# A change to a kernel

A Trainium2 kernel in Tile. Each change is traced through the code before it is run; then its result is given, and at the end why.

## The inputs

From the reference program:

~~~python
D_MODEL = 2048
BATCH = 1
SEQ = 512
DEPTH = 1
D_MIX = D_MODEL
N_MIXERS = 4
MIX_W = D_MIX // N_MIXERS
IN_COLS = 6 * MIX_W
S5_GROUP_CH = 16
S5_GROUPS = MIX_W // S5_GROUP_CH
S5_STATE = 64
CONV_WIDTH = 31
LRU_HEADS = 8
LRU_HEAD_DIM = MIX_W // LRU_HEADS
LRU_CONV_WIDTH = 4
LRU_C = 8.0
POOL_WINDOWS = (2, 4, 8, 16)
POOL_GROUP_W = MIX_W // len(POOL_WINDOWS)
FFN_DIM = 5504
FFN_CONV_WIDTH = 3
EPS = 1e-6
kernel_name = "hybrid_parallel_s5_conformer_rglru_pool"
_first_inputs = setup_inputs
_narrow_inputs = setup_inputs
~~~

The reference program's inputs, by name, type and shape:

~~~text
x: float32 [1, 512, 2048]
norm_mix_g: float32 [1, 2048]
w_in: float32 [1, 2048, 3072]
s5_lam_re: float32 [1, 32, 64]
s5_lam_im: float32 [1, 32, 64]
s5_log_step: float32 [1, 32]
s5_b_re: float32 [1, 32, 64, 16]
s5_b_im: float32 [1, 32, 64, 16]
s5_c_re: float32 [1, 32, 16, 64]
s5_c_im: float32 [1, 32, 16, 64]
s5_d: float32 [1, 512]
s5_w_glu: float32 [1, 512, 512]
s5_b_glu: float32 [1, 512]
cv_w_dw: float32 [1, 31, 512]
cv_b_dw: float32 [1, 512]
cv_ln_g: float32 [1, 512]
cv_ln_b: float32 [1, 512]
cv_w_pw: float32 [1, 512, 512]
cv_b_pw: float32 [1, 512]
lru_w_conv: float32 [1, 4, 512]
lru_b_conv: float32 [1, 512]
lru_w_r: float32 [1, 8, 64, 64]
lru_b_r: float32 [1, 512]
lru_w_i: float32 [1, 8, 64, 64]
lru_b_i: float32 [1, 512]
lru_lam: float32 [1, 512]
pool_w: float32 [1, 4, 128, 128]
pool_scale: float32 [1, 512]
w_out: float32 [1, 2048, 2048]
norm_ffn_g: float32 [1, 2048]
ffn_w_up: float32 [1, 2048, 11008]
ffn_w_dw: float32 [1, 3, 5504]
ffn_b_dw: float32 [1, 5504]
ffn_w_down: float32 [1, 5504, 2048]
norm_final_g: float32 [2048]
~~~

## The kernel

This version passes the check below. Parts that the changes do not touch are left out, as marked.

~~~python
import numpy as np
import concourse.bacc as _bacc
import concourse.bass as bass
import concourse.tile as tile
from concourse import mybir
from concourse.bass_utils import run_bass_kernel_spmd as _run
F32 = mybir.dt.float32
F32R = mybir.dt.float32r
I32 = mybir.dt.int32
AF = mybir.ActivationFunctionType
ALU = mybir.AluOpType
ADD, SUB, MUL = ALU.add, ALU.subtract, ALU.mult
P = 128
D = 2048
S = 512
KT = D // P
MW = 512
FFN = 5504
NF = FFN // P
EPS = 1e-6
CW = 31
PACK = [
# ... lines 23 to 27 left out
OFF = {}
# ... lines 29 to 32 left out
NPACK = _o
NS = 272
MAGIC = 12582912.0
HALF1 = 22
class Kernel:
    def __init__(self, tc, a, out):
        self.tc, self.nc, self.a, self.out = tc, tc.nc, a, out
        self.gens = []
    def prm(self, name, i=0, n=1):
        o, _ = OFF[name]
        return self.par[:, o + i:o + i + n]
    def tt(self, out, x, y, op, eng=None):
        (eng or self.nc.vector).tensor_tensor(out, x, y, op=op)
    def stt(self, out, x, s, y, op0, op1):
        self.nc.vector.scalar_tensor_tensor(out, x, s, y, op0=op0, op1=op1)
    def ts(self, out, x, s0, s1, op0, op1=None, eng=None):
        eng = eng or self.nc.vector
        if op1 is None:
            eng.tensor_scalar(out, x, s0, None, op0=op0)
        else:
            eng.tensor_scalar(out, x, s0, s1, op0=op0, op1=op1)
    def act(self, out, x, f, scale=1.0, bias=0.0):
        self.nc.scalar.activation(out, x, f, scale=scale, bias=bias)
    def tmp(self, tag, w=512, dt=F32, pool=None):
        self.nt += 1
        return (pool or self.tp).tile([P, w], dt, tag=tag, name=f"{tag}_{self.nt}")
    def at(self, i, dt=F32R):
        self.nt += 1
        return self.ap.tile([P, S], dt, tag=f"A{i}", name=f"A{i}_{self.nt}")
    def mt(self, i, dt=F32):
        self.nt += 1
        return self.mp.tile([P, S], dt, tag=f"M{i}", name=f"M{i}_{self.nt}")
    def pa(self, w=512):
        self.nt += 1
        return self.psA.tile([P, w], F32, tag="a", name=f"pa{self.nt}")
    def pb(self, w=512):
        self.nt += 1
        return self.psB.tile([P, w], F32, tag="b", name=f"pb{self.nt}")
    def mm(self, ps, l, r, start, stop):
        self.nc.tensor.matmul(ps, lhsT=l, rhs=r, start=start, stop=stop)
    def mm3(self, ps, lh, ll, rh, rl, start, stop):
        self.mm(ps, lh, rh, start, False)
        self.mm(ps, lh, rl, False, False)
        self.mm(ps, ll, rh, False, stop)
    def split_to(self, hi, lo, src, scale=None):
        if scale is None:
            self.nc.scalar.copy(hi, src)
            self.tt(lo, src, hi.bitcast(F32), SUB)
        else:
            self.act(hi, src, AF.Copy, scale=scale)
            self.stt(lo, src, scale, hi.bitcast(F32), MUL, SUB)
    def split(self, src, tag):
        hi, lo = self.tmp(tag + "h", dt=F32R), self.tmp(tag + "l", dt=F32R)
        self.split_to(hi, lo, src)
        return hi, lo
    def plan(self, srcs):
        self.srcs, self.staged, self.used = srcs, {}, 0
    def stage_upto(self, n):
        n = min(n, len(self.srcs))
        while len(self.staged) < n:
            i = len(self.staged)
            with self.tc.high_priority(self.hp):
                raw = self.wp.tile([P, 1024], F32, tag="raw", name=f"raw{i}")
                src = self.srcs[i]
                dst = raw if src.ndim == 2 else raw.rearrange("p (k c)->p k c", k=src.shape[1])
                hi = self.wp.tile([P, 1024], F32R, tag="hi", name=f"hi{i}")
                lo = self.wp.tile([P, 1024], F32R, tag="lo", name=f"lo{i}")
                if i == 0:
                    for k in range(2):
                        c = slice(512 * k, 512 * k + 512)
                        self.nc.sync.dma_start(raw[:, c], src[:, k])
                        self.split_to(hi[:, c], lo[:, c], raw[:, c])
                else:
                    self.nc.sync.dma_start(dst, src)
                    self.split_to(hi, lo, raw)
            self.staged[i] = (hi, lo)
    def chunk(self):
        self.stage_upto(self.used + 2)
        c = self.staged[self.used]
        self.used += 1
        return c
    def add(self, gen, weight):
        self.gens.append((gen, weight))
    def pump(self, budget):
        idle = 0
        while budget > 0 and self.gens and idle < len(self.gens):
            g, w = self.gens.pop(0)
            self.gens.append((g, w))
            try:
                for n in range(w):
                    cost = next(g)
                    if cost is None:
                        idle += 1
                        break
                    idle = 0
                    budget -= cost
            except StopIteration:
                self.gens.pop()
                idle = 0
    def finish(self, gen):
        self.gens = [(g, w) for g, w in self.gens if g is not gen]
        for _ in gen:
            pass
    def rstd_bc(self, acc, n, dst):
        nc = self.nc
        ps = self.pb()
        for t in range(4):
            self.mm(ps[:, t:t + 1], acc[:, t * P:(t + 1) * P], self.ones[:, 0:1], True, True)
        r = self.tmp("tiny", 16, pool=self.cp)
        v, s, y, w = r[:, 0:4], r[:, 4:8], r[:, 8:12], r[:, 12:16]
        self.ts(v, ps[:, 0:4], 1.0 / n, EPS, MUL, ADD)
        self.act(s, v, AF.Sqrt)
        nc.vector.reciprocal(y, s)
        self.tt(w, y, y, MUL)
        self.tt(w, w, v, MUL)
        self.ts(w, w, -0.5, 1.5, MUL, ADD)
        self.tt(y, y, w, MUL)
        ps2 = self.pb()
        for t in range(4):
            self.mm(ps2[:, t * P:(t + 1) * P], y[:, t:t + 1].broadcast_to([P, P]), self.prm("eye", 0, 128), True, True)
        nc.scalar.copy(dst, ps2)
    def exp_acc(self, out, x, k, r, t, d, ki):
        self.ts(k, x, 1.4426950408889634, MAGIC, MUL, ADD)
        yield 400
        self.ts(k, k, MAGIC, None, SUB)
        self.stt(r, k, -0.693359375, x, MUL, ADD)
        yield 800
        self.stt(r, k, 2.12194440e-4, r, MUL, ADD)
        self.act(t, r, AF.Tanh, scale=0.5)
        self.ts(d, t, -1.0, 1.0, MUL, ADD)
        yield 800
        self.nc.vector.reciprocal(d, d)
        yield 1900
        self.stt(out, t, 1.0, d, ADD, MUL)
        self.ts(k, k, 127.0, 0.0, ADD, ALU.max)
        yield 800
        self.ts(k, k, 255.0, 8388608.0, ALU.min, MUL)
        self.nc.vector.tensor_copy(ki, k)
        yield 800
        self.tt(out, out, ki.bitcast(F32), MUL)
        yield 400
    def s5_prep(self):
        nc, a = self.nc, self.a
        V = nc.vector
        with self.tc.tile_pool(name="prep", bufs=1) as pp:
            cnt = [0]
            def T(w=NS, dt=F32):
                cnt[0] += 1
                return pp.tile([P, w], dt, name=f"pr{cnt[0]}")
            self.BB = [self.mt(12 + e).rearrange("p (r c)->p r c", r=2) for e in range(2)]
            self.CC = [self.mt(14 + e).rearrange("p (r c)->p r c", r=2) for e in range(2)]
            lam = pp.tile([P, 3, NS], F32, name="lamp")
            nc.sync.dma_start(lam, a["s5_lam"])
            bch = pp.tile([P, 2, 256], F32, name="bch")
            nc.sync.dma_start(bch, a["s5_bch"])
            bst = pp.tile([P, 2, 256], F32, name="bst")
            nc.sync.dma_start(bst, a["s5_bst"])
            cst = pp.tile([P, 2, 256], F32, name="cst")
# ... lines 191 to 199 left out
            self.ts(k, th, 0.15915494309189535, MAGIC, MUL, ADD)
            self.ts(k, k, MAGIC, None, SUB)
            yield 800
            self.stt(th, k, -6.28125, th, MUL, ADD)
# ... lines 204 to 210 left out
            self.act(sh, th, AF.Sin, scale=0.5)
            em, ea, q2 = T(), T(), T()
            self.act(t, ar, AF.Tanh, scale=0.5)
            self.ts(d, t, -1.0, 1.0, MUL, ADD)
            yield 400
            V.reciprocal(d, d)
            yield 1900
            self.stt(em, t, 2.0, d, MUL, MUL)
            self.ts(ea, em, 1.0, None, ADD)
            yield 800
            self.stt(q2, sh, 2.0, sh, MUL, MUL)
# ... lines 222 to 260 left out
            def cmul(o_r, o_i, xr, xi, yr, yi, wa):
                self.tt(o_r, xr, yr, MUL, nc.gpsimd)
                self.tt(wa, xi, yi, MUL, nc.gpsimd)
                self.tt(o_r, o_r, wa, SUB, nc.gpsimd)
                self.tt(o_i, xr, yi, MUL, nc.gpsimd)
                self.tt(wa, xi, yr, MUL, nc.gpsimd)
                self.tt(o_i, o_i, wa, ADD, nc.gpsimd)
            wa = T(256)
            BB = self.BB
# ... lines 270 to 279 left out
            CC = self.CC
# ... lines 281 to 286 left out
            b32 = pp.tile([P, 2, 16, 32], F32, name="b32")
            c32 = pp.tile([P, 2, 2, 16, 32], F32, name="c32")
            nc.gpsimd.memset(b32, 0.0)
            nc.gpsimd.memset(c32, 0.0)
            for gp in range(2):
                h, c = slice(64 * gp, 64 * gp + 64), slice(16 * gp, 16 * gp + 16)
                nc.scalar.copy(b32[h, 0, :, c], br2[h])
                nc.scalar.copy(b32[h, 1, :, c], bi2[h])
                nc.scalar.copy(c32[h, 0, 0, :, c], v3(cst[:, 0])[h])
                nc.scalar.mul(c32[h, 0, 1, :, c], v3(cst[:, 1])[h], -1.0)
                nc.scalar.copy(c32[h, 1, 0, :, c], v3(CC[0][:, 0])[h])
                nc.scalar.copy(c32[h, 1, 1, :, c], cl[h])
            ps = self.pb()
            for m in range(2):
                for j in range(16):
                    q, jj = divmod(j, 4)
                    o = ps[32 * jj:32 * jj + 32, 128 * m + 32 * q:128 * m + 32 * q + 32]
                    self.mm(o, b32[:, 0, j], c32[:, m, 0, j], True, False)
                    self.mm(o, b32[:, 1, j], c32[:, m, 1, j], False, True)
            yield 10
            for jj in range(4):
                rows = slice(32 * jj, 32 * jj + 32)
                for m, t, o in ((0, 0, 0), (1, 0, 64), (0, 1, 64)):
                    c0 = o + 32 * (jj % 2)
                    src = ps[rows, 128 * m:128 * m + 128].rearrange("p (q c)->p q c", q=4)
                    dh, dl = (x[rows, :, t, c0:c0 + 32] for x in (self.Dh, self.Dl))
                    nc.scalar.copy(dh, src)
                    self.tt(dl, src, dh.bitcast(F32), SUB)
                yield 600
    def s5_main(self):
        nc = self.nc
        sp = self.s5p
        for q in range(4):
            u = self.mixed[q]
            uh = sp.tile([P, 2, 256], F32R, tag="uh", name=f"uh{q}")
            ul = sp.tile([P, 2, 256], F32R, tag="ul", name=f"ul{q}")
            u3 = u.rearrange("p (t i)->p t i", t=2)
            nc.scalar.copy(uh, u3)
            self.tt(ul, u3, uh.bitcast(F32), SUB)
            yield 600
            bh = sp.tile([P, 2, 2, 2, 64], F32R, tag="bh", name=f"bh{q}")
            bl = sp.tile([P, 2, 2, 2, 64], F32R, tag="bl", name=f"bl{q}")
            for e in range(2):
                for gp in range(2):
                    m = self.prm("mask", gp)
                    self.ts(bh[:, e, :, gp], self.BB[e][:, :, 64 * q:64 * q + 64], m, None, MUL)
                    self.stt(bl[:, e, :, gp], self.BB[e][:, :, 64 * q:64 * q + 64], m, bh[:, e, :, gp].bitcast(F32), MUL, SUB)
                yield 800
            X = sp.tile([P, 4, 2, 257], F32, tag="X", name=f"X{q}")
            nc.gpsimd.memset(X[:, :, :, 0:1], 0.0)
            for jj in range(4):
                rows = slice(32 * jj, 32 * jj + 32)
                ps = self.pb().rearrange("p (r i)->p r i", r=2)
                for ri in range(2):
                    for e in range(2):
                        l_h, l_l = bh[rows, e, ri], bl[rows, e, ri]
                        self.mm3(ps[:, ri], l_h, l_l, uh[rows, e], ul[rows, e], e == 0, e == 1)
                nc.scalar.copy(X[:, jj, :, 1:257], ps)
                yield 10
            for lev, dd, up in [(l, 1 << l, True) for l in range(8)] + [(l, 1 << l, False) for l in range(6, -1, -1)]:
                if up:
                    tgt, srcs = slice(2 * dd, 257, 2 * dd), slice(dd, 257 - dd, 2 * dd)
                    n = 128 // dd
                else:
                    tgt, srcs = slice(3 * dd, 257, 2 * dd), slice(2 * dd, 257 - dd, 2 * dd)
                    n = 128 // dd - 1
                if n >= 100:
                    for jj in range(4):
                        j = 4 * q + jj
                        Tg, Y = X[:, jj, :, tgt], X[:, jj, :, srcs]
                        w = lambda c: self.PW[:, lev, c, j:j + 1]
                        self.stt(Tg, Y, w(0), Tg, MUL, ADD)
                        self.stt(Tg[:, 0], Y[:, 1], w(1), Tg[:, 0], MUL, ADD)
# ... lines 360 to 374 left out
            for e in range(2):
                for gp in range(2):
                    hs = slice(64 * gp, 64 * gp + 64)
                    for par in range(2):
                        c0 = 64 * e + 32 * par + 16 * gp
                        s = self.CC[e][hs].rearrange("p r (q w t h)->p r q w t h", q=4, w=2, t=2)[:, :, q, :, par, :]
                        dh = cp[hs, 0].rearrange("p r (w t) c->p r w t c", t=2)[:, :, :, par, c0:c0 + 16]
                        dl = cp[hs, 1].rearrange("p r (w t) c->p r w t c", t=2)[:, :, :, par, c0:c0 + 16]
                        nc.gpsimd.tensor_copy(dh, s)
                        self.tt(dl, s, dh.bitcast(F32), SUB, nc.gpsimd)
            yield 10
            yq = self.tmp("bk1")
            for pair in range(2):
                ps = self.pb(256)
                r64 = slice(64 * pair, 64 * pair + 64)
                for t in range(2):
                    self.mm3(ps, self.Dh[r64, q, t], self.Dl[r64, q, t], uh[r64, t], ul[r64, t], t == 0, False)
                for par in range(2):
                    jj = 2 * pair + par
                    xh = sp.tile([P, 2, 256], F32R, tag="xh", name=f"xh{q}_{jj}")
                    xl = sp.tile([P, 2, 256], F32R, tag="xl", name=f"xl{q}_{jj}")
                    nc.scalar.copy(xh, X[:, jj, :, 0:256])
                    self.tt(xl, X[:, jj, :, 0:256], xh.bitcast(F32), SUB)
                    yield 610
                    for ri in range(2):
                        self.mm3(ps, cp[:, 0, ri, jj], cp[:, 1, ri, jj], xh[:, ri], xl[:, ri], False, par == 1 and ri == 1)
                yp = sp.tile([P, 256], F32, tag="yp", name=f"yp{q}_{pair}")
                nc.scalar.copy(yp, ps)
                for e in range(2):
                    nc.gpsimd.dma_start(yq[r64, 256 * e:256 * e + 256], yp[64 * e:64 * e + 64])
                yield 10
            y = self.tmp("bk2")
            self.stt(y.rearrange("p (i t)->p t i", t=2), u3, self.prm("s5_d", q), yq.rearrange("p (t i)->p t i", t=2), MUL, ADD)
            yield 663
            self.act(u, y, AF.Gelu_apprx_tanh)
            yield 10
        self.s5_done = True
    def square(self, ins):
        ps = [self.pb() for _ in range(4)]
        for k in range(4):
            if k % 2 == 0:
                wh, wl = self.chunk()
            xh, xl = ins(k)
            for o in range(4):
                c = slice((k % 2) * 512 + o * P, (k % 2) * 512 + o * P + P)
                self.mm3(ps[o], wh[:, c], wl[:, c], xh, xl, k == 0, k == 3)
        return ps
    def cv_in(self, c, pv, pg):
        hv, gg = self.tmp("cva"), self.tmp("cva")
        self.stt(hv, pv, 0.5, self.rstd, MUL, MUL)
        self.tt(gg, pg, self.rstd, MUL)
        self.act(gg, gg, AF.Tanh, scale=0.5)
        h = self.tmp("h")
        self.stt(h, gg, 1.0, hv, ADD, MUL)
        return (h,)
    def dwconv(self, acc, x, taps, name, c, bias):
        w = lambda d: self.prm(name, c * taps + taps - 1 - d)
        self.act(acc, x, AF.Identity, scale=w(0), bias=self.prm(bias, c))
        yield 10
        for d in range(1, taps):
            self.stt(acc[:, d:], x[:, 0:S - d], w(d), acc[:, d:], MUL, ADD)
            yield 663
    def cv_conv(self, c, h):
        acc = self.mt(4 + c)
        self.mixed[4 + c] = acc
        yield from self.dwconv(acc, h, CW, "cv_w", c, "cv_b")
    def cv_norm(self):
        nc = self.nc
        accs = self.mixed[4:8]
        s1 = self.tmp("cvb")
        self.tt(s1, accs[0], accs[1], ADD)
        for c in (2, 3):
            self.tt(s1, s1, accs[c], ADD)
            yield 600
        mu = self.pb()
        self.mm(mu, self.inv, s1, True, True)
        for c in range(4):
            self.tt(accs[c], accs[c], mu, SUB)
            yield 600
        s2 = self.tmp("cvb")
        nc.scalar.square(s2, accs[0])
        for c in range(1, 4):
            sq = self.tmp("cvc")
            nc.scalar.square(sq, accs[c])
            self.tt(s2, s2, sq, ADD)
            yield 600
        rs = self.tmp("cvb")
        self.rstd_bc(s2, MW, rs)
        yield 1000
        for c in range(4):
            t = self.tmp("cvc")
            self.tt(accs[c], accs[c], rs, MUL)
            g, b = self.half[:, 4 + c:5 + c], self.half[:, 8 + c:9 + c]
            self.act(t, accs[c], AF.Tanh, scale=g, bias=b)
# ... lines 469 to 471 left out
    def lru_in(self, c, px, pg):
        x, g = self.tmp("h"), self.mt(8 + c)
        self.tt(x, px, self.rstd, MUL)
        self.tt(g, pg, self.rstd, MUL)
        self.act(g, g, AF.Gelu_apprx_tanh)
        self.mixed[8 + c] = g
        return (x,)
    def lru(self, c, x):
        nc = self.nc
        raw = self.tmp("swr", 256)
# ... lines 482 to 486 left out
        xc = self.tmp("l_x")
        yield from self.dwconv(xc, x, 4, "lru_w", c, "lru_b")
        xh, xl = self.split(xc, "lx")
        yield 600
        pr, pi = self.pb(), self.pb()
        self.mm3(pr, wh[:, 0:P], wl[:, 0:P], xh, xl, True, True)
        self.mm3(pi, wh[:, P:], wl[:, P:], xh, xl, True, True)
        r, i, a, z = (self.tmp(t) for t in ("l_r", "l_i", "l_a", "l_z"))
        self.act(r, pr, AF.Tanh, scale=0.5, bias=self.half[:, 12 + c:13 + c])
        self.act(i, pi, AF.Tanh, scale=0.5, bias=self.half[:, 16 + c:17 + c])
        yield 10
# ... lines 498 to 501 left out
        for _ in range(2):
# ... lines 503 to 517 left out
    def pool_in(self, c, px):
        x = self.tmp("h")
        self.tt(x, px, self.rstd, MUL)
        return (x,)
# ... lines 522 to 538 left out
    def pool_out(self, c, hi, lo):
        raw = self.tmp("swr", 256)
        self.nc.gpsimd.dma_start(raw[:, 0:P], self.a["pool_w"][c])
        wh, wl = self.tmp("swh", 256, F32R), self.tmp("swl", 256, F32R)
        self.split_to(wh[:, 0:P], wl[:, 0:P], raw[:, 0:P])
        xh, xl = self.split(self.mixed[12 + c], "lx")
        ps = self.pb()
        self.mm3(ps, wh[:, 0:P], wl[:, 0:P], xh, xl, True, True)
        self.split_to(hi, lo, ps, self.prm("pool_s", c))
    def consts(self):
# ... lines 549 to 559 left out
        x, e, k, r, t, d, s, s2, p, m = v[:10]
# ... lines 561 to 571 left out
        for c in (13, 11, 9, 7, 5, 3, 1):
            self.tt(p, p, s2, MUL)
            self.ts(p, p, 1.0 / c, None, ADD)
            yield 300
        self.tt(p, p, s, MUL)
        self.stt(m, p, 2.0, m, MUL, ADD)
        self.ts(self.lc[:, 0:4], m, -4.0, None, MUL)
        self.ts(self.lc[:, 4:8], m, 2.0, None, MUL)
        yield 500
    def main(self):
        tc, nc, a = self.tc, self.nc, self.a
        self.nt = 0
        self.hp = 2000
        self.bud = 4000
        self.s5_done = False
        with (
            tc.manual_schedule(engines={mybir.EngineType.SP}),
            tc.tile_pool(name="cp", bufs=1) as cp,
            tc.tile_pool(name="ap", bufs=1) as ap,
            tc.tile_pool(name="mp", bufs=1) as mp,
            tc.tile_pool(name="wp", bufs=2) as wp,
            tc.tile_pool(name="psA", bufs=4, space=bass.MemoryType.PSUM) as psA,
            tc.tile_pool(name="psB", bufs=4, space=bass.MemoryType.PSUM) as psB,
        ):
# ... lines 596 to 617 left out
            self.par = cp.tile([P, NPACK], F32, name="par")
            self.ones = cp.tile([P, 1], F32, name="ones")
            nc.vector.memset(self.ones, 1.0)
            self.inv = cp.tile([P, P], F32, name="inv")
            nc.vector.memset(self.inv, 1.0 / MW)
            self.half = cp.tile([P, 20], F32, name="half")
            self.lc = cp.tile([P, 8], F32, name="lc")
            self.rstd = cp.tile([P, S], F32, name="rstd")
            self.mixed = [None] * 16
            with tc.tile_pool(name="s5k", bufs=1) as s5k:
                self.PW = s5k.tile([P, 8, 3, 16], F32, name="PW")
                self.Dh = s5k.tile([P, 4, 2, P], F32R, name="Dh")
                self.Dl = s5k.tile([P, 4, 2, P], F32R, name="Dl")
                nc.gpsimd.memset(self.Dh.bitcast(F32), 0.0)
                nc.gpsimd.memset(self.Dl.bitcast(F32), 0.0)
                self.mixers(s5k)
            self.tail()
    def xload(self, kt):
        nc = self.nc
        with self.tc.high_priority(self.hp):
            x = self.mt(kt)
            nc.sync.dma_start(x, self.a["xT"][:, kt])
            self.hh[kt], self.hl[kt] = self.at(kt), self.at(16 + kt)
            self.split_to(self.hh[kt], self.hl[kt], x, self.gmix[:, kt:kt + 1])
            if kt == 0:
                nc.scalar.square(self.acc, x)
            else:
                q = self.tmp("sq")
                nc.scalar.square(q, x)
                self.tt(self.acc, self.acc, q, ADD, nc.gpsimd)
    def proj_tile(self, budget):
        ps = self.pa()
        for h in range(2):
            wh, wl = self.chunk()
            for k in range(8):
                kt = 8 * h + k
                c = slice(k * P, k * P + P)
                self.mm3(ps, wh[:, c], wl[:, c], self.hh[kt], self.hl[kt], kt == 0, kt == 15)
            if h == 0:
                self.pump(budget)
        return ps
    def mixers(self, s5k):
        tc, nc = self.tc, self.nc
        self.hh, self.hl = [None] * 16, [None] * 16
        with tc.tile_pool(name="tp0", bufs=2) as tp0:
            self.tp = tp0
            self.gmix = tp0.tile([P, 16], F32, name="gmix")
            nc.sync.dma_start(self.gmix, self.a["g_mix"])
            self.acc = self.tmp("acc")
            ps = [self.pa() for _ in range(4)]
            self.stage_upto(1)
            for kt in (0, 1):
                self.xload(kt)
            prep = None
            for i in range(8):
                if i < 7:
# ... lines 674 to 676 left out
                if i == 2:
                    nc.sync.dma_start(self.par, self.a["par"])
                    prep = self.s5_prep()
                    self.add(prep, 1)
                wh, wl = self.chunk()
                for k, o in [(k, o) for k in range(2) for o in range(4)] if i < 7 else [(k, o) for o in range(4) for k in range(2)]:
                    kt = 2 * i + k
                    c = slice(k * S + o * P, k * S + o * P + P)
                    self.mm3(ps[o], wh[:, c], wl[:, c], self.hh[kt], self.hl[kt], kt == 0, kt == 15)
                if i == 5:
                    with tc.high_priority(self.hp):
                        self.rstd_bc(self.acc, D, self.rstd)
                self.pump(3500)
            for q in range(4):
                u = self.mt(q)
                self.mixed[q] = u
                v = lambda x: x.rearrange("p (i t)->p t i", t=2)
                self.tt(u.rearrange("p (t i)->p t i", t=2), v(ps[q]), v(self.rstd), MUL)
            first = self.proj_tile(self.bud)
            self.finish(prep)
        with (
            tc.tile_pool(name="tp", bufs=1) as tp,
            tc.tile_pool(name="tp2", bufs=2) as tp2,
            tc.tile_pool(name="tp4", bufs=4) as tp4,
            tc.tile_pool(name="s5p", bufs=1) as s5p,
        ):
            self.tp, self.s5p = tp, s5p
            many = {"cva": tp2, "cvb": tp2, "cvc": tp2, "h": tp4}
            base_tmp = self.tmp
            self.tmp = lambda tag, w=512, dt=F32, pool=None: base_tmp(tag, w, dt, pool or many.get(tag))
            self.Cpad = s5p.tile([P, 2, 2, 4, P], F32R, name="Cpad")
            nc.gpsimd.memset(self.Cpad.bitcast(F32), 0.0)
            s5, cv, lp = self.s5_main(), self.chain(0), self.chain(1)
            self.add(lp, 3)
            self.add(cv, 3)
            self.add(s5, 2)
            cst = self.consts()
            self.add(cst, 1)
            self.inbox, self.done = [[], []], [0, 0]
            for n in range(12):
                c = n % 4
                if n == 3:
                    self.finish(cst)
                fin, run = ((self.cv_in, self.cv_conv), (self.lru_in, self.lru), (self.pool_in, self.pool))[n // 4]
                ps = [first] if n == 0 else []
                ps += [self.proj_tile(self.bud) for _ in range((2 if n < 8 else 1) - len(ps))]
                self.until(n - 3)
                self.inbox[n >= 4].append((run, (c,) + fin(c, *ps)))
            self.until(12)
            self.out_proj(s5, cv)
            self.tmp = base_tmp
    def until(self, n):
        while self.done[0] < min(n, 4) or self.done[1] < n - 4:
            self.pump(500)
    def chain(self, i):
        while self.done[i] < (4, 8)[i]:
            if self.done[i] >= len(self.inbox[i]):
                yield None
                continue
            f, args = self.inbox[i][self.done[i]]
            yield from f(*args)
            self.done[i] += 1
        if i == 0:
            yield from self.cv_norm()
    def out_proj(self, s5, cv):
        tc, nc, a = self.tc, self.nc, self.a
        mh, ml = [None] * 16, [None] * 16
        for c in range(4):
            mh[8 + c], ml[8 + c] = self.at(c), self.at(4 + c)
            self.split_to(mh[8 + c], ml[8 + c], self.mixed[8 + c])
        self.x2 = [self.at(16 + d, F32) for d in range(16)]
        for d in range(16):
            nc.gpsimd.dma_start(self.x2[d], a["xT"][:, d])
        for c in range(4):
            mh[12 + c], ml[12 + c] = self.at(8 + c), self.at(12 + c)
            self.pool_out(c, mh[12 + c], ml[12 + c])
        def quad(q, order, budget):
            ps = [self.pa() for _ in range(4)]
            for n, k0 in enumerate(order):
                wh, wl = self.chunk()
                for k, o in [(k, o) for k in range(2) for o in range(4)] if n < 3 else [(k, o) for o in range(4) for k in range(2)]:
                    c = slice(k * S + o * P, k * S + o * P + P)
                    self.mm3(ps[o], wh[:, c], wl[:, c], mh[k0 + k], ml[k0 + k], n == 0 and k == 0, n == 3 and k == 1)
                self.pump(budget)
            return ps
        for q in range(4):
            ps = quad(q, (8, 10, 12, 14), self.bud)
            for o in range(4):
                self.tt(self.x2[4 * q + o], self.x2[4 * q + o], ps[o], ADD)
        self.finish(cv)
        def sin(base):
            def f(k):
                h, l = self.tmp("l_r" if k % 2 else "l_a", dt=F32R), self.tmp("l_i" if k % 2 else "l_z", dt=F32R)
                self.split_to(h, l, self.mixed[base + k])
                return h, l
            return f
        ps = self.square(sin(4))
        for c in range(4):
            self.act(self.mixed[4 + c], ps[c], AF.Identity, bias=self.prm("b_pw", c))
        self.finish(s5)
        ps = self.square(sin(0))
        for o in range(4):
            t = self.tmp("cva")
            self.act(t, ps[o], AF.Tanh, scale=0.5, bias=self.half[:, o:o + 1])
            self.stt(self.mixed[o], t, 1.0, self.mixed[o], ADD, MUL)
        for n, k in enumerate((4, 5, 6, 7, 0, 1, 2, 3)):
            mh[k], ml[k] = self.at(2 * n), self.at(2 * n + 1)
            self.split_to(mh[k], ml[k], self.mixed[k], 0.5 if k < 4 else None)
        self.quad = quad
    def tail(self):
        tc, nc, a = self.tc, self.nc, self.a
        self.gens = []
        with tc.tile_pool(name="bp", bufs=1) as bp, tc.tile_pool(name="fp", bufs=2) as fp:
            self.tp = fp
            h2, l2 = [], []
            acc = fp.tile([P, S], F32, tag="acc", name="acc2")
            for q in range(4):
                ps = self.quad(q, (4, 6, 0, 2), 0)
                for o in range(4):
                    d = 4 * q + o
                    x = self.x2[d]
                    self.tt(x, x, ps[o], ADD)
                    h2.append(bp.tile([P, S], F32R, name=f"h2_{d}"))
                    l2.append(bp.tile([P, S], F32R, name=f"l2_{d}"))
                    self.split_to(h2[d], l2[d], x, self.prm("g_ffn", d))
                    self.sumsq(acc, x, d == 0)
            rstd = self.cp.tile([P, S], F32, name="rstd2")
            self.rstd_bc(acc, D, rstd)
            acc = fp.tile([P, S], F32, tag="acc", name="acc3")
            for f0, f1 in ((0, HALF1), (HALF1, NF)):
                acts = []
                for f in range(f0, f1):
                    pp = []
                    for t in range(2):
                        ps = self.pa() if t == 0 else self.pb()
                        pp.append(ps)
                        for h in range(2):
                            wh, wl = self.chunk()
# ... lines 815 to 829 left out
                for sw in range(2):
                    ps = [self.pa() if d < 4 else self.pb() for d in range(8)]
                    for n, f in enumerate(range(f0, f1)):
# ... lines 833 to 835 left out
                        for d in range(8):
                            c = slice(d * P, d * P + P)
                            self.mm3(ps[d], wh[:, c], wl[:, c], ah, al, n == 0, f == f1 - 1)
                    for d in range(8):
                        x = self.x2[8 * sw + d]
                        self.tt(x, x, ps[d], ADD)
                        if f1 == NF:
                            self.sumsq(acc, x, sw == 0 and d == 0)
            self.rstd_bc(acc, D, rstd)
            for d in range(16):
                x = self.x2[d]
                self.stt(x, x, self.prm("g_fin", d), rstd, MUL, MUL)
                nc.sync.dma_start(self.out[:, d], x)
    def sumsq(self, acc, x, first):
        if first:
            self.nc.scalar.square(acc, x)
        else:
            q = self.tmp("sq")
            self.nc.scalar.square(q, x)
            self.tt(acc, acc, q, ADD)
def kernel(x, norm_mix_g, w_in, s5_lam_re, s5_lam_im, s5_log_step, s5_b_re, s5_b_im,
           s5_c_re, s5_c_im, s5_d, s5_w_glu, s5_b_glu, cv_w_dw, cv_b_dw, cv_ln_g, cv_ln_b,
# ... lines 858 to 861 left out
    C = np.ascontiguousarray
# ... lines 863 to 875 left out
    par = C(np.concatenate([vals[n].astype(np.float32) for n, _ in PACK], 1))
# ... lines 877 to 885 left out
    def diag(w):
        o = np.zeros((P, 4, P), np.float32)
        for h in range(8):
            r = slice(64 * (h % 2), 64 * (h % 2) + 64)
            o[r, h // 2, r] = f(w)[h]
        return o
    tiles = lambda w: C(f(w).reshape(KT, P, -1, P).transpose(2, 1, 0, 3))
    ins = {
        "par": par, "g_mix": C(col(norm_mix_g[0])), "xT": C(kt(f(x)[0].T)), "w_a": C(kt(f(w_in)[0, :, :MW])), "w_b": tiles(f(w_in)[0, :, MW:]),
# ... lines 895 to 900 left out
    aps = {n: nc.dram_tensor(n, v.shape, F32, kind="ExternalInput").ap() for n, v in ins.items()}
    out = nc.dram_tensor("out", (P, KT, S), F32, kind="ExternalOutput").ap()
# ... lines 903 to 908 left out
~~~

## The check

Each version is built for the chip and then run in the instruction-level simulator with its race detector on. The run must end, and the outputs must be finite and agree with the reference within bounds. A version can fail by a data race, a semaphore race, a deadlock, NaN or inf, wrong values, a read of memory that it has not written, or a refusal by the build. The simulator fills memory that was never written with NaN and refuses most reads of bytes that still belong to an earlier tile. Tile gives a tile its slot at its first write; tiles of one tag take their slots in the order in which the code first writes them, while other ready work may be reordered; a deadlock over slots is found when the kernel is built.

## Change 1, to the kernel above

~~~diff
--- before.py
+++ after.py
@@ -37,7 +37,6 @@
 class Kernel:
     def __init__(self, tc, a, out):
         self.tc, self.nc, self.a, self.out = tc, tc.nc, a, out
-        self.gens = []
     def prm(self, name, i=0, n=1):
         o, _ = OFF[name]
         return self.par[:, o + i:o + i + n]
@@ -110,47 +109,92 @@
         self.stage_upto(self.used + 2)
         c = self.staged[self.used]
         self.used += 1
+        self.front()
         return c
     def add(self, gen, weight):
         self.gens.append((gen, weight))
+    def step(self, gw):
+        try:
+            v = next(gw[0])
+        except StopIteration:
+            return "end"
+        if v == "PE":
+            self.parked.append(gw)
+        elif v == "S":
+            self.waiting.append(gw)
+        return v
+    def front(self):
+        parked, self.parked = self.parked, []
+        self.gens += self.waiting
+        self.waiting = []
+        for gw in parked:
+            v = self.step(gw)
+            if v not in ("PE", "S", "end"):
+                self.fresh.append(gw)
+    def after(self, budget):
+        pending, self.pending = self.pending, []
+        for f in pending:
+            f()
+            budget -= 600
+        fresh, self.fresh = self.fresh, []
+        for gw in fresh:
+            v = self.step(gw)
+            if v not in ("PE", "S", "end"):
+                self.gens.append(gw)
+        self.pump(budget)
     def pump(self, budget):
         idle = 0
         while budget > 0 and self.gens and idle < len(self.gens):
-            g, w = self.gens.pop(0)
-            self.gens.append((g, w))
-            try:
-                for n in range(w):
-                    cost = next(g)
-                    if cost is None:
-                        idle += 1
-                        break
-                    idle = 0
-                    budget -= cost
-            except StopIteration:
-                self.gens.pop()
+            gw = self.gens.pop(0)
+            keep = True
+            for _ in range(gw[1]):
+                v = self.step(gw)
+                if v in ("PE", "S", "end"):
+                    keep = False
+                    break
+                if v is None:
+                    idle += 1
+                    break
                 idle = 0
+                budget -= v
+            if keep:
+                self.gens.append(gw)
+    def alive(self, gen):
+        return any(g is gen for g, _ in self.gens + self.parked + self.waiting + self.fresh)
     def finish(self, gen):
-        self.gens = [(g, w) for g, w in self.gens if g is not gen]
-        for _ in gen:
-            pass
+        while self.alive(gen):
+            self.front()
+            self.after(2000)
     def rstd_bc(self, acc, n, dst):
         nc = self.nc
+        yield "PE"
         ps = self.pb()
         for t in range(4):
             self.mm(ps[:, t:t + 1], acc[:, t * P:(t + 1) * P], self.ones[:, 0:1], True, True)
         r = self.tmp("tiny", 16, pool=self.cp)
         v, s, y, w = r[:, 0:4], r[:, 4:8], r[:, 8:12], r[:, 12:16]
+        yield 10
         self.ts(v, ps[:, 0:4], 1.0 / n, EPS, MUL, ADD)
         self.act(s, v, AF.Sqrt)
+        yield 200
         nc.vector.reciprocal(y, s)
+        yield 200
         self.tt(w, y, y, MUL)
+        yield 200
         self.tt(w, w, v, MUL)
+        yield 200
         self.ts(w, w, -0.5, 1.5, MUL, ADD)
+        yield 200
         self.tt(y, y, w, MUL)
+        yield "PE"
         ps2 = self.pb()
         for t in range(4):
             self.mm(ps2[:, t * P:(t + 1) * P], y[:, t:t + 1].broadcast_to([P, P]), self.prm("eye", 0, 128), True, True)
         nc.scalar.copy(dst, ps2)
+        yield 10
+    def run(self, gen):
+        for _ in gen:
+            pass
     def exp_acc(self, out, x, k, r, t, d, ki):
         self.ts(k, x, 1.4426950408889634, MAGIC, MUL, ADD)
         yield 400
@@ -159,8 +203,9 @@
         yield 800
         self.stt(r, k, 2.12194440e-4, r, MUL, ADD)
         self.act(t, r, AF.Tanh, scale=0.5)
+        yield "S"
         self.ts(d, t, -1.0, 1.0, MUL, ADD)
-        yield 800
+        yield 400
         self.nc.vector.reciprocal(d, d)
         yield 1900
         self.stt(out, t, 1.0, d, ADD, MUL)
@@ -211,6 +256,7 @@
             self.act(sh, th, AF.Sin, scale=0.5)
             em, ea, q2 = T(), T(), T()
             self.act(t, ar, AF.Tanh, scale=0.5)
+            yield "S"
             self.ts(d, t, -1.0, 1.0, MUL, ADD)
             yield 400
             V.reciprocal(d, d)
@@ -296,6 +342,8 @@
                 nc.scalar.mul(c32[h, 0, 1, :, c], v3(cst[:, 1])[h], -1.0)
                 nc.scalar.copy(c32[h, 1, 0, :, c], v3(CC[0][:, 0])[h])
                 nc.scalar.copy(c32[h, 1, 1, :, c], cl[h])
+            yield "S"
+            yield "PE"
             ps = self.pb()
             for m in range(2):
                 for j in range(16):
@@ -312,7 +360,7 @@
                     dh, dl = (x[rows, :, t, c0:c0 + 32] for x in (self.Dh, self.Dl))
                     nc.scalar.copy(dh, src)
                     self.tt(dl, src, dh.bitcast(F32), SUB)
-                yield 600
+            yield 2400
     def s5_main(self):
         nc = self.nc
         sp = self.s5p
@@ -334,14 +382,20 @@
                 yield 800
             X = sp.tile([P, 4, 2, 257], F32, tag="X", name=f"X{q}")
             nc.gpsimd.memset(X[:, :, :, 0:1], 0.0)
-            for jj in range(4):
-                rows = slice(32 * jj, 32 * jj + 32)
-                ps = self.pb().rearrange("p (r i)->p r i", r=2)
-                for ri in range(2):
-                    for e in range(2):
-                        l_h, l_l = bh[rows, e, ri], bl[rows, e, ri]
-                        self.mm3(ps[:, ri], l_h, l_l, uh[rows, e], ul[rows, e], e == 0, e == 1)
-                nc.scalar.copy(X[:, jj, :, 1:257], ps)
+            for pair in range(2):
+                yield "PE"
+                pss = []
+                for jj in (2 * pair, 2 * pair + 1):
+                    rows = slice(32 * jj, 32 * jj + 32)
+                    ps = self.pb().rearrange("p (r i)->p r i", r=2)
+                    for ri in range(2):
+                        for e in range(2):
+                            l_h, l_l = bh[rows, e, ri], bl[rows, e, ri]
+                            self.mm3(ps[:, ri], l_h, l_l, uh[rows, e], ul[rows, e], e == 0, e == 1)
+                    pss.append(ps)
+                yield 10
+                for w in range(2):
+                    nc.scalar.copy(X[:, 2 * pair + w, :, 1:257], pss[w])
                 yield 10
             for lev, dd, up in [(l, 1 << l, True) for l in range(8)] + [(l, 1 << l, False) for l in range(6, -1, -1)]:
                 if up:
@@ -385,24 +439,33 @@
             yield 10
             yq = self.tmp("bk1")
             for pair in range(2):
+                xs = []
+                for par in range(2):
+                    jj = 2 * pair + par
+                    xh = self.tmp("xh", dt=F32R).rearrange("p (r i)->p r i", r=2)
+                    xl = self.tmp("xl", dt=F32R).rearrange("p (r i)->p r i", r=2)
+                    nc.scalar.copy(xh, X[:, jj, :, 0:256])
+                    yield 10
+                    self.tt(xl, X[:, jj, :, 0:256], xh.bitcast(F32), SUB)
+                    xs.append((xh, xl))
+                    yield 610
+                yield "PE"
                 ps = self.pb(256)
                 r64 = slice(64 * pair, 64 * pair + 64)
                 for t in range(2):
                     self.mm3(ps, self.Dh[r64, q, t], self.Dl[r64, q, t], uh[r64, t], ul[r64, t], t == 0, False)
                 for par in range(2):
-                    jj = 2 * pair + par
-                    xh = sp.tile([P, 2, 256], F32R, tag="xh", name=f"xh{q}_{jj}")
-                    xl = sp.tile([P, 2, 256], F32R, tag="xl", name=f"xl{q}_{jj}")
-                    nc.scalar.copy(xh, X[:, jj, :, 0:256])
-                    self.tt(xl, X[:, jj, :, 0:256], xh.bitcast(F32), SUB)
-                    yield 610
+                    xh, xl = xs[par]
                     for ri in range(2):
+                        jj = 2 * pair + par
                         self.mm3(ps, cp[:, 0, ri, jj], cp[:, 1, ri, jj], xh[:, ri], xl[:, ri], False, par == 1 and ri == 1)
+                yield 10
                 yp = sp.tile([P, 256], F32, tag="yp", name=f"yp{q}_{pair}")
                 nc.scalar.copy(yp, ps)
                 for e in range(2):
                     nc.gpsimd.dma_start(yq[r64, 256 * e:256 * e + 256], yp[64 * e:64 * e + 64])
                 yield 10
+            yield "S"
             y = self.tmp("bk2")
             self.stt(y.rearrange("p (i t)->p t i", t=2), u3, self.prm("s5_d", q), yq.rearrange("p (t i)->p t i", t=2), MUL, ADD)
             yield 663
@@ -446,23 +509,24 @@
         for c in (2, 3):
             self.tt(s1, s1, accs[c], ADD)
             yield 600
+        yield "PE"
         mu = self.pb()
         self.mm(mu, self.inv, s1, True, True)
+        yield 10
         for c in range(4):
             self.tt(accs[c], accs[c], mu, SUB)
-            yield 600
+        yield 2400
         s2 = self.tmp("cvb")
         nc.scalar.square(s2, accs[0])
         for c in range(1, 4):
-            sq = self.tmp("cvc")
+            sq = self.tmp("cva")
             nc.scalar.square(sq, accs[c])
             self.tt(s2, s2, sq, ADD)
             yield 600
         rs = self.tmp("cvb")
-        self.rstd_bc(s2, MW, rs)
-        yield 1000
+        yield from self.rstd_bc(s2, MW, rs)
         for c in range(4):
-            t = self.tmp("cvc")
+            t = self.tmp("cva")
             self.tt(accs[c], accs[c], rs, MUL)
             g, b = self.half[:, 4 + c:5 + c], self.half[:, 8 + c:9 + c]
             self.act(t, accs[c], AF.Tanh, scale=g, bias=b)
@@ -488,9 +552,11 @@
         yield from self.dwconv(xc, x, 4, "lru_w", c, "lru_b")
         xh, xl = self.split(xc, "lx")
         yield 600
+        yield "PE"
         pr, pi = self.pb(), self.pb()
         self.mm3(pr, wh[:, 0:P], wl[:, 0:P], xh, xl, True, True)
         self.mm3(pi, wh[:, P:], wl[:, P:], xh, xl, True, True)
+        yield 10
         r, i, a, z = (self.tmp(t) for t in ("l_r", "l_i", "l_a", "l_z"))
         self.act(r, pr, AF.Tanh, scale=0.5, bias=self.half[:, 12 + c:13 + c])
         self.act(i, pi, AF.Tanh, scale=0.5, bias=self.half[:, 16 + c:17 + c])
@@ -583,9 +649,9 @@
         self.nt = 0
         self.hp = 2000
         self.bud = 4000
+        self.gens, self.parked, self.waiting, self.fresh, self.pending = [], [], [], [], []
         self.s5_done = False
         with (
-            tc.manual_schedule(engines={mybir.EngineType.SP}),
             tc.tile_pool(name="cp", bufs=1) as cp,
             tc.tile_pool(name="ap", bufs=1) as ap,
             tc.tile_pool(name="mp", bufs=1) as mp,
@@ -630,7 +696,8 @@
                 self.Dl = s5k.tile([P, 4, 2, P], F32R, name="Dl")
                 nc.gpsimd.memset(self.Dh.bitcast(F32), 0.0)
                 nc.gpsimd.memset(self.Dl.bitcast(F32), 0.0)
-                self.mixers(s5k)
+                with tc.manual_schedule(engines=None):
+                    self.mixers(s5k)
             self.tail()
     def xload(self, kt):
         nc = self.nc
@@ -653,8 +720,7 @@
                 kt = 8 * h + k
                 c = slice(k * P, k * P + P)
                 self.mm3(ps, wh[:, c], wl[:, c], self.hh[kt], self.hl[kt], kt == 0, kt == 15)
-            if h == 0:
-                self.pump(budget)
+            self.after(budget)
         return ps
     def mixers(self, s5k):
         tc, nc = self.tc, self.nc
@@ -678,20 +744,21 @@
                     nc.sync.dma_start(self.par, self.a["par"])
                     prep = self.s5_prep()
                     self.add(prep, 1)
+                if i == 4:
+                    self.add(self.rstd_bc(self.acc, D, self.rstd), 1)
                 wh, wl = self.chunk()
                 for k, o in [(k, o) for k in range(2) for o in range(4)] if i < 7 else [(k, o) for o in range(4) for k in range(2)]:
                     kt = 2 * i + k
                     c = slice(k * S + o * P, k * S + o * P + P)
                     self.mm3(ps[o], wh[:, c], wl[:, c], self.hh[kt], self.hl[kt], kt == 0, kt == 15)
-                if i == 5:
-                    with tc.high_priority(self.hp):
-                        self.rstd_bc(self.acc, D, self.rstd)
-                self.pump(3500)
-            for q in range(4):
+                self.after(3500)
+            def u_in(q):
                 u = self.mt(q)
                 self.mixed[q] = u
                 v = lambda x: x.rearrange("p (i t)->p t i", t=2)
                 self.tt(u.rearrange("p (t i)->p t i", t=2), v(ps[q]), v(self.rstd), MUL)
+            for q in range(4):
+                self.pending.append(lambda q=q: u_in(q))
             first = self.proj_tile(self.bud)
             self.finish(prep)
         with (
@@ -701,7 +768,7 @@
             tc.tile_pool(name="s5p", bufs=1) as s5p,
         ):
             self.tp, self.s5p = tp, s5p
-            many = {"cva": tp2, "cvb": tp2, "cvc": tp2, "h": tp4}
+            many = {"cva": tp2, "cvb": tp2, "xh": tp2, "xl": tp2, "h": tp4}
             base_tmp = self.tmp
             self.tmp = lambda tag, w=512, dt=F32, pool=None: base_tmp(tag, w, dt, pool or many.get(tag))
             self.Cpad = s5p.tile([P, 2, 2, 4, P], F32R, name="Cpad")
@@ -721,13 +788,15 @@
                 ps = [first] if n == 0 else []
                 ps += [self.proj_tile(self.bud) for _ in range((2 if n < 8 else 1) - len(ps))]
                 self.until(n - 3)
-                self.inbox[n >= 4].append((run, (c,) + fin(c, *ps)))
+                self.pending.append(lambda i=int(n >= 4), c=c, fin=fin, run=run, ps=ps: self.inbox[i].append((run, (c,) + fin(c, *ps))))
+            self.after(2000)
             self.until(12)
             self.out_proj(s5, cv)
             self.tmp = base_tmp
     def until(self, n):
         while self.done[0] < min(n, 4) or self.done[1] < n - 4:
-            self.pump(500)
+            self.front()
+            self.after(500)
     def chain(self, i):
         while self.done[i] < (4, 8)[i]:
             if self.done[i] >= len(self.inbox[i]):
@@ -757,12 +826,15 @@
                 for k, o in [(k, o) for k in range(2) for o in range(4)] if n < 3 else [(k, o) for o in range(4) for k in range(2)]:
                     c = slice(k * S + o * P, k * S + o * P + P)
                     self.mm3(ps[o], wh[:, c], wl[:, c], mh[k0 + k], ml[k0 + k], n == 0 and k == 0, n == 3 and k == 1)
-                self.pump(budget)
+                self.after(budget)
             return ps
+        def resid(q, ps):
+            for o in range(4):
+                self.tt(self.x2[4 * q + o], self.x2[4 * q + o], ps[o], ADD)
         for q in range(4):
             ps = quad(q, (8, 10, 12, 14), self.bud)
-            for o in range(4):
-                self.tt(self.x2[4 * q + o], self.x2[4 * q + o], ps[o], ADD)
+            self.pending.append(lambda q=q, ps=ps: resid(q, ps))
+        self.after(0)
         self.finish(cv)
         def sin(base):
             def f(k):
@@ -785,7 +857,6 @@
         self.quad = quad
     def tail(self):
         tc, nc, a = self.tc, self.nc, self.a
-        self.gens = []
         with tc.tile_pool(name="bp", bufs=1) as bp, tc.tile_pool(name="fp", bufs=2) as fp:
             self.tp = fp
             h2, l2 = [], []
@@ -801,7 +872,7 @@
                     self.split_to(h2[d], l2[d], x, self.prm("g_ffn", d))
                     self.sumsq(acc, x, d == 0)
             rstd = self.cp.tile([P, S], F32, name="rstd2")
-            self.rstd_bc(acc, D, rstd)
+            self.run(self.rstd_bc(acc, D, rstd))
             acc = fp.tile([P, S], F32, tag="acc", name="acc3")
             for f0, f1 in ((0, HALF1), (HALF1, NF)):
                 acts = []
@@ -841,7 +912,7 @@
                         self.tt(x, x, ps[d], ADD)
                         if f1 == NF:
                             self.sumsq(acc, x, sw == 0 and d == 0)
-            self.rstd_bc(acc, D, rstd)
+            self.run(self.rstd_bc(acc, D, rstd))
             for d in range(16):
                 x = self.x2[d]
                 self.stt(x, x, self.prm("g_fin", d), rstd, MUL, MUL)
~~~

### Trace

1. Hunks in order.
- `__init__` loses `self.gens`; `main` now sets `gens, parked, waiting, fresh, pending`.
- `chunk` calls `front()` after taking its pair; `step`, `front`, `after`, `pump`, `alive`, `finish` are new or rewritten.
- `rstd_bc` becomes a generator (tags "b" and "tiny"); `run` drains one.
- `exp_acc` and `s5_prep` yield "S"/"PE"; the last `s5_prep` loop yields once.
- `s5_main` uses two "b" tiles per pair and moves `xh`/`xl` from `s5p` to `tp2`.
- `cv_norm` replaces "cvc" by "cva"; `lru` splits its matmuls from their readers.
- `manual_schedule` changes from SP over everything to `engines=None` over `mixers`.
- `u_in`, the `inbox` appends and `resid` go to `pending`; `proj_tile` and `quad` call `after`.
- `tail` drops the reset of `gens` and uses `run`.

2. Scheduler protocol. Can a generator be lost or stepped twice? `pump` pops it and re-appends it only if `keep`. "PE" puts it in `parked`, "S" in `waiting`, "end" drops it. `front` empties `parked`, adds `waiting` to `gens`, and puts an ordinary yield into `fresh`; `after` steps `fresh` and returns it to `gens`. `None` from `chain` is in no special tuple, so it is kept and counted in `idle`. Every path has exactly one owner, and `alive` looks in all four lists.

3. Mean square. Does `acc` hold all 16 tiles when read? `add` occurs at `i == 4`; a new generator is only in `gens`, so the first pump merely reaches `yield "PE"`. The earliest matmul reading `acc` is in the `front` of the chunk at `i == 5`. The old call stood in that same iteration after the chunk. Any `xload` in the omitted lines 674 to 676 stands above both places, so the set of tiles is unchanged.

4. Is `self.rstd` written before `u_in` reads it? After `i=5`, the fresh step emits `ts` and `Sqrt`. Five more steps reach the second "PE": reciprocal, three small operations, then the last multiply. Three pumps of 3500 (i=5, 6, 7) remain. With only `prep` as partner at weight 1 and printed costs mostly 400 to 800, a round costs about 1000, so about three to four steps come per pump. A 1900 step loses about one. The matmuls and `nc.scalar.copy(dst, ps2)` are then emitted by the `front` of `i=7`, or at latest in that of the first `proj_tile` chunk; `u_in` runs in the `after` of that chunk. Part of `s5_prep` is omitted, so its costs are not all visible, but five steps over three pumps leave slack.

5. Tag "a", four slots. The first phase holds `ps[0..3]`; `first` writes a fifth tile at h=0, before `u_in` in the code. Does PE wait on something behind it? PE waits for the DVE read of `ps[0]`. DVE before that read has the staging split of the next chunk, whose wp slot belongs to chunk `used-1`, with matmuls already issued. `rstd` was produced by earlier PE work. DVE is not held by the blocked matmul. In `quad`, q=1 writes four tiles in the slots of q=0 and `resid(0)` runs in the first `after`; it needs only q=0's matmuls. In the n loop, two pending tiles plus one new tile stay within four until the first `after`. Closed.

6. Tag "b", four slots, with several parked generators. s5 can take 2, lru 2, `cv_norm` 1: five in one `front`. The fifth matmul waits for the first generator's reader. Where the fifth tile is `mu`, that reader is the first stepped in `fresh`, on ACT or DVE, and uses only PE work before the fifth tile. Pending functions precede it, but they read "a" tiles whose matmuls were finished in issue order earlier. Apart from `ps2` of `rstd_bc`, which is copied in the `front` step itself, each generator reads all its "b" tiles in its single fresh step: both `pss`, both `pr`/`pi`, all four subtractions of `mu`. So no "b" tile survives an `after` without its reader issued.

7. `square` calls `chunk`, hence `front`, with no `after` inside. If s5 were parked there, two s5 tiles plus four of `square` exceed four slots, and the ACT split at k=2 (slot `l_a` of k=0) would wait for PE while PE waits for a later ACT copy. That would be a cycle. Is s5 alive then? `self.BB` and `self.CC` occupy M12 to M15, which s5 reads to its last q; `mixed[12 + c]` is produced by `pool` before `until(12)` ends. The body of `pool` is omitted, so a wait there is not visible; the flag `s5_done` exists, is set to True only at the end of `s5_main`, and no printed line reads it.

8. Correction to leaving step 7 on the flag: count without it. After `until(12)`, 16 quad chunks each bring a `front` and a budget of 4000. s5 has five stops per q (four "PE", one "S"), and shares this phase only with about 15 steps of `cv_norm`. Before that are 38 `after` calls in the projections plus those of `until`. About two s5 steps come per round, so roughly 100 of 192 are done by then. The remainder fits 64000 of budget. Either way s5 is expected to have ended; this stays the thinnest place.

9. Waiting loops. `until(n-3)` at n needs task n-4; its inbox entry was made by a `pending` call in an earlier `after`. `until(12)` is preceded by `self.after(2000)`. "h" has four slots: task n writes after task n-4 is done. No starvation follows: every `until` trip calls `front`, releasing "PE" and "S".

10. Closures. `u_in` captures `ps` of `mixers` late; `ps` is rebound only in the n loop, and `pending` is emptied in `first`'s first `after`. The other lambdas bind `ps=ps`, `q=q`, `c=c`.

11. `xh`/`xl`. Two tiles of [128, 512] per pair and two slots per tag; the next pair's first write waits for this pair's matmuls, issued earlier. Cost: four slots of 2 KiB instead of two, plus 4 KiB, while "cvc" frees two slots, minus 4 KiB. `xh` is F32R written by an ACT copy and read back through `bitcast(F32)`, as before. In `cv_norm`, "cva" is shared only with `cv_in`, whose four tasks end before `cv_norm`, and later with `out_proj`. "cvb": `rs` takes the slot of `s1`, last read by the `mu` matmul. "tiny" is used by `cv_norm` after the mixer statistic.

12. PSUM. The Trainium skill's PSUM page says two accumulation groups open at once in one bank and quadrant that both use `first_mm` break each other's bits. Here each `pb()` tile has its own bank, and in-bank groups follow one another as before. In `s5_main`, the ri=0 and ri=1 groups of a tile remain sequential. The yields never split an open group: all matmuls of one tile lie between two yields.

13. `consts`: its tags are omitted. It now finishes by shared pumping rather than alone, so another generator may run beside it longer. Nothing printed shows a shared tag. In `tail`, leftover `gens` are harmless: `after(0)` does not pump, and `run` ignores the strings.

14. Weighing: no printed line gives a certain fault. The operations and values are unchanged, only their order moves. The riskiest new access is the matmul of `square` after a `front`, closed by s5's expected end before `out_proj` reaches it; next is `u_in` reading `rstd`, closed by the copy emitted by the `front` at i=7 or of the first `proj_tile` chunk. Should it fail, a slot deadlock under in-order engines is the likeliest way. A pass is forecast.

Verdict before the run: it passes the check (chance of passing: 71 in 100).

### Result

The version passed the check.

## Why change 1 passed

A near version deadlocked:

~~~text
DeadlockException: Deadlock detected!
Tile xh_236_2591 (needed by I-2593, InstTensorCopy from kernel.py::447) is waiting for a slot of tag 'xh' of pool 'tp' (bufs=1); all of that tag's slots are held by xh_232_2552.
Tile raw43_2765 (needed by I-2768, InstDMACopy from kernel.py::105) is waiting for a slot of tag 'raw' of pool 'wp' (bufs=2); all of that tag's slots are held by raw41_2601, raw42_2696.
If the tiles on a line above must be live at the same time, raise bufs= for their tag or give some of them another tag.
  line 974, in kernel: with tile.TileContext(nc) as tc:
~~~

From that version to this one:

~~~diff
--- before.py
+++ after.py
@@ -520,5 +520,5 @@
         nc.scalar.square(s2, accs[0])
         for c in range(1, 4):
-            sq = self.tmp("cvc")
+            sq = self.tmp("cva")
             nc.scalar.square(sq, accs[c])
             self.tt(s2, s2, sq, ADD)
@@ -527,5 +527,5 @@
         yield from self.rstd_bc(s2, MW, rs)
         for c in range(4):
-            t = self.tmp("cvc")
+            t = self.tmp("cva")
             self.tt(accs[c], accs[c], rs, MUL)
             g, b = self.half[:, 4 + c:5 + c], self.half[:, 8 + c:9 + c]
@@ -769,5 +769,5 @@
         ):
             self.tp, self.s5p = tp, s5p
-            many = {"cva": tp2, "cvb": tp2, "cvc": tp2, "h": tp4}
+            many = {"cva": tp2, "cvb": tp2, "xh": tp2, "xl": tp2, "h": tp4}
             base_tmp = self.tmp
             self.tmp = lambda tag, w=512, dt=F32, pool=None: base_tmp(tag, w, dt, pool or many.get(tag))
~~~

The place most easily broken is `xh`/`xl` in `s5_main`. The change fills `xs` with both `par` tiles before `yield "PE"`, and the matmuls that read them come only after it. The first `xh` is therefore still owed a read when `nc.scalar.copy(xh, ...)` writes the second. In the kernel before the change, each tile's matmuls followed its own copy and subtraction in the same trip, so one slot sufficed.

What keeps it right is `"xh": tp2, "xl": tp2` in `many`: two slots for two live tiles. The next pair's first write then needs only the release of this pair's first tile, whose matmuls are already emitted.

The near version lacks those entries, so `many.get(tag)` gives nothing and the tiles fall to `tp` with `bufs=1`. The message names exactly this: `xh_236_2591`, needed by I-2593, waits while `xh_232_2552` holds the only slot. The holder's matmul reads come after the waiting copy in code order.

The `raw43_2765` line is likely a consequence: staging work stuck behind the blocked copy keeps `raw41_2601` and `raw42_2696` held.

The deciding rule comes from the code and the message: tiles of one tag that must be live together need as many slots.

On a chip. No chip run of this version is shown, and a pass in the simulator leaves that open.

The trace in hindsight. The forecast was right. Step 11 decided it: "Two tiles of [128, 512] per pair and two slots per tag", with the release by this pair's matmuls. It did not say what one slot would do, and step 14 ranked `square` above it.

Step 8 is false in one of its counts: "about 15 steps of `cv_norm`". The printed yields are 17 before its last loop: 8 of its own and 9 from `rstd_bc`.

Steps 4, 7, 8 and 13 rest on left-out lines or estimates: the costs of `s5_prep`, the body of `pool`, the tags of `consts`. The pass settles that no such deadlock or early `rstd` read occurred in this build. It does not show whether s5 had ended before `square`. No second fault was asserted.

To carry over. When a change gathers several tiles of one tag before the matmuls that read them, count the tiles live together against that tag's `bufs`, including which pool the tag falls back to, and check that the next write waits only on reads already emitted.
